# A change to a kernel

A Trainium2 kernel in raw Bass. Each change is traced through the code before it is run; then its result is given, and at the end why.

## The inputs

From the reference program:

~~~python
D_MODEL = 1024
BATCH = 1
SEQ = 1024
DEPTH = 1
HEAD_DIM = 64
N_Q_HEADS = 16
N_KV_HEADS = 4
Q_PER_KV = N_Q_HEADS // N_KV_HEADS
ATTN_WIDTH = N_Q_HEADS * HEAD_DIM
KV_WIDTH = N_KV_HEADS * HEAD_DIM
DILATED_PATTERNS = ((128, 1), (512, 4), (2048, 16))
ATTN_BLOCK = 128
ROPE_THETA = 10000.0
SSM_HEADS = 16
SSM_HEAD_DIM = 64
SSM_WIDTH = SSM_HEADS * SSM_HEAD_DIM
SSM_STATE = 128
SSM_GROUPS = 2
SSM_HEADS_PER_GROUP = SSM_HEADS // SSM_GROUPS
BC_WIDTH = SSM_GROUPS * SSM_STATE
CONV_WIDTH = 4
CONV_CHANNELS = SSM_WIDTH + 2 * BC_WIDTH
SSD_CHUNK = 128
DT_MIN = 0.001
DT_MAX = 0.1
A_INIT_MIN = 1.0
A_INIT_MAX = 16.0
MIX_WIDTH = ATTN_WIDTH + SSM_WIDTH
IN_SPLITS = (
    ATTN_WIDTH,
    ATTN_WIDTH + KV_WIDTH,
    ATTN_WIDTH + 2 * KV_WIDTH,
    ATTN_WIDTH + 2 * KV_WIDTH + CONV_CHANNELS,
    ATTN_WIDTH + 2 * KV_WIDTH + CONV_CHANNELS + SSM_WIDTH,
)
IN_PROJ_COLS = IN_SPLITS[-1] + SSM_HEADS
D_FF = 2816
MACARON_WEIGHT = 0.5
NORM_EPS = 1e-6
~~~

The reference program's inputs, by name, type and shape:

~~~text
x: float32 [1, 1024, 1024]
positions: int32 [1, 1024]
ffn1_pre_norm: float32 [1, 1024]
ffn1_w_gate: float32 [1, 1024, 2816]
ffn1_w_up: float32 [1, 1024, 2816]
ffn1_w_down: float32 [1, 2816, 1024]
ffn1_post_norm: float32 [1, 1024]
mix_pre_norm: float32 [1, 1024]
w_in: float32 [1, 1024, 4112]
conv_w: float32 [1, 4, 1536]
conv_b: float32 [1, 1536]
dt_bias: float32 [1, 16]
a_log: float32 [1, 16]
d_skip: float32 [1, 16]
ssm_norm: float32 [1, 1024]
w_out: float32 [1, 2048, 1024]
mix_post_norm: float32 [1, 1024]
ffn2_pre_norm: float32 [1, 1024]
ffn2_w_gate: float32 [1, 1024, 2816]
ffn2_w_up: float32 [1, 1024, 2816]
ffn2_w_down: float32 [1, 2816, 1024]
ffn2_post_norm: float32 [1, 1024]
~~~

## The kernel

This version passes the check below. Parts that the changes do not touch are left out, as marked.

~~~python
from contextlib import ExitStack
import numpy as np
import concourse.bass as bass
from concourse import mybir
F32 = mybir.dt.float32
FR = mybir.dt.float32r
I32 = mybir.dt.int32
ALU = mybir.AluOpType
ACT = mybir.ActivationFunctionType
P = 128
S = 1024
D = 1024
KT = D // P
HALF = 512
NH2 = S // HALF
FF = 2816
FT = FF // P
FG = FT // 2
HD = 64
HEADS = 16
KVH = 4
CH = S // P
# ... lines 23 to 29 left out
NORM_COLS = {"ffn1_pre": 0, "ffn1_post": 8, "mix_pre": 16, "mix_post": 24, "ffn2_pre": 32, "ffn2_post": 40}
CONVW, CONVB, SSMN, DSK, INVF, EPSC = 48, 96, 108, 116, 124, 125
NCOLS = 126
# ... lines 33 to 41 left out
def build(nc, a):
    with ExitStack() as ctx:
        sems = {}
        def sem(name):
            if name[:3] in ("f1_", "f2_"):
                name = "ff_" + name[3:]
            if name not in sems:
                sems[name] = ctx.enter_context(nc.semaphore(name))
            return sems[name]
        map_base = -(-nc.sbuf_base // 64) * 64
        def at(name, kb, shape, dt=F32):
            return nc.alloc_sbuf_tensor_at(name, shape, dt, offset=map_base + int(kb * KB))
        def wait(eng, name, value):
            if not isinstance(value, int) or value > 0:
                eng.wait_ge(sem(name), value + (FFN_COUNTS[name[3:]] if name[:3] == "f2_" else 0))
        nh = at("norm_hi", 0, [P, KT, S], FR)
        nl = at("norm_lo", 32, [P, KT, S], FR)
# ... lines 59 to 64 left out
        raww = at("raw_tile", 152, [P, KT, P])
        wh = at("tile_hi", 156, [P, 2, KT, P], FR)
        wl = at("tile_lo", 164, [P, 2, KT, P], FR)
# ... lines 68 to 75 left out
        rb = at("rstd_rows", 192, [P, S])
        cos = at("cos", 196, [P, S])
        sin = at("sin", 200, [P, S])
# ... lines 79 to 81 left out
        rot = at("rot", 205.5, [P, P])
        cols = at("cols", 206, [P, NCOLS])
        rc0 = at("rms_col", 206.5, [P, CH])
        rc = at("rstd_col", 206.53125, [P, CH])
        hcols = at("half_post_cols", 206.5625, [P, 48])
        ang = at("angle", 172, [P, S])
        turns = at("turns", 176, [P, S])
        qh = at("q_hi", 64, [P, 2, S], FR)
        ql = at("q_lo", 72, [P, 2, S], FR)
        kh = at("k_hi", 80, [P, S], FR)
        kl = at("k_lo", 84, [P, S], FR)
        vg = at("v_hi_lo", 88, [P, CH, 2, HD], FR)
        pe0 = at("probs_even", 92, [P, 4, 7 * P])
        pe1 = at("probs_odd", 106, [P, 4, 8 * P])
        pth = at("probs_t_hi", 122, [P, 2, 4, P], FR)
        ptl = at("probs_t_lo", 126, [P, 2, 4, P], FR)
        attg = at("att_group", 130, [P, 2, S])
        mask = at("mask", 138, [P, S])
        vall = at("v_all", 142, [P, CH, 256])
        dtr = at("dt_raw", 150, [P, CH, HEADS])
        nmax = at("neg_max", 150.5, [P, 8])
# ... lines 103 to 110 stand in the diff
        xbc = at("xbc", 64, [P, XBC_T, S])
        cv = at("conv_in", 112, [P, 2, S + 4])
        ct = at("conv_out", 121, [P, 2, S])
        zt = at("z_scaled", 129, [P, 2, S])
# ... lines 115 to 133 left out
        psum = ctx.enter_context(nc.psum_tensor("psum", [P, 8, 512], F32))
        def banks(b, n=1):
            return psum[:, b:b + n, :].rearrange("p b n -> p (b n)")
        x1 = nc.dram_tensor("x1_scratch", (KT, P, S), F32).ap()
# ... lines 138 to 140 left out
        cum = nc.dram_tensor("cum_scratch", (P, P), F32).ap()
        def past(t, name):
            per = {"in": 16 * KT // 2, "out": 16 * KT, "a_sq": 2 * KT, "a_sum": 2 * KT}.get(name, KT)
            return per * (int(t[1]) if name in ("hi", "lo", "sq", "sum") else int(t[1]) - 1)
        RSTD = {t: n + 1 for n, t in enumerate(
            ("t0_pre", "t1_post", "t1_pre", "gt0", "gt1", "t2_post", "t2_pre", "t3_post"))}
        def tile_of(ap, n):
            return ap[bass.ds(n, 1)].rearrange("a p ... -> (a p) ...") if not isinstance(n, int) else ap[n]
        block = ctx.enter_context(nc.Block())
        def rstd_pe_cols(pe, ready, value):
            pe.wait_ge(sem(ready), value)
            for c in range(CH):
                mm = pe.matmul(psum[:, 6, c:c + 1], sqs[:, c * P:(c + 1) * P], ones[:, 0:1], start=True, stop=True)
            mm.then_inc(sem("rstd_sum_cols"), 1)
        def rstd_act(act, t, n):
            act.wait_ge(sem("rstd_sum_cols"), RSTD[t])
            act.activation(rc0[:], psum[:, 6, 0:CH], ACT.Sqrt, bias=cols[:, EPSC:EPSC + 1], scale=1.0 / n)\
               .then_inc(sem("rstd_rms"), 1)
            act.wait_ge(sem("rstd_row_mm"), RSTD[t])
            act.copy(rb[:], banks(4, 2)).then_inc(sem("rstd_rb"), 1)
        def rstd_dve(v, t):
            v.wait_ge(sem("rstd_rms"), RSTD[t])
            v.reciprocal(rc[:], rc0[:]).then_inc(sem("rstd_rc"), 1)
            v.wait_ge(sem("rstd_rc"), RSTD[t])
            v.tensor_tensor(diag[:], ident[:].unsqueeze(1).to_broadcast([P, CH, P]),
                            rc[:].unsqueeze(2).to_broadcast([P, CH, P]), ALU.mult).then_inc(sem("rstd_diag"), 1)
        def rstd_pe_rows(pe, t):
            pe.wait_ge(sem("rstd_diag"), RSTD[t])
            for h in range(NH2):
                mm = pe.matmul(banks(4 + h), ones[:], diag[:, 4 * h:4 * h + 4, :].rearrange("p a b -> p (a b)"),
                               start=True, stop=True)
            mm.then_inc(sem("rstd_row_mm"), 1)
        def post_act(act, t, done, base):
            for h in range(NH2):
                for d in range(KT):
                    n = past(t, "a_sq") + h * KT + d
                    wait(act, done, base + h * KT + d + 1)
                    if h or d >= 4:
# ... lines 179 to 195 stand in the diff
                                       in1=nh[:, k, :].bitcast(F32), op0=ALU.mult, op1=ALU.subtract)\
                 .then_inc(sem("turn_lo"), 1)
            for k in range(KT):
                if post is not None:
                    v.wait_ge(sem("rstd_rb"), RSTD[t + "_post"])
                    v.tensor_tensor(acc[:, k, :], acc[:, k, :], rb[:], ALU.mult).then_inc(sem("turn_scaled"), 1)
                    v.wait_ge(sem(f"turn_in{k % 2}"), past(t, "in") + 16 * (k // 2 + 1))
                    v.wait_ge(sem("turn_scaled"), past(t, "scaled") + k + 1)
                    v.scalar_tensor_tensor(out=acc[:, k, :], in0=acc[:, k, :], scalar=post[:, k:k + 1],
# ... lines 205 to 213 stand in the diff
                else:
                    act.wait_ge(sem(f"x_in{k}"), 16)
                act.activation(nh[:, k, :], acc[:, k, :], ACT.Copy, scale=cols[:, pre + k:pre + k + 1])\
                   .then_inc(sem("turn_hi"), 1)
# ... lines 218 to 223 stand in the diff
                if k == 0:
                    g.tensor_copy(sqs[:], sq[:, 0, :]).then_inc(sem("turn_sum"), 1)
                else:
                    g.wait_ge(sem("turn_sum"), past(t, "sum") + k)
                    g.tensor_tensor(sqs[:], sqs[:], sq[:, k % 2, :], ALU.add).then_inc(sem("turn_sum"), 1)
        def ffn_sp(sp, p, wgu, wd, start):
            start(sp)
            sp.dma_start(rawg[:], wgu[0]).then_inc(sem(p + "_gu_in"), 16)
            sp.dma_start(raww[:], wd[0]).then_inc(sem(p + "_d_in"), 16)
# ... lines 233 to 237 left out
        def ffn_pe(pe, p, t):
# ... lines 239 to 243 left out
            def body(i, first):
                for s in range(2):
                    wait(pe, p + "_gu_lo", 2 * i + s + 1)
                    if first and s == 0:
                        for k in range(KT):
                            pe.wait_ge(sem("turn_lo"), past(t, "lo") + k + 1)
                            for h in range(NH2):
                                for m in range(2):
                                    mm = pair(2 * h + m, s, m, k, h)
# ... lines 253 to 267 left out
                        pe.wait_ge(sem("rstd_rb"), RSTD[t + "_pre"])
# ... lines 269 to 282 left out
        def down_dve(v, p, i, first, last=False, t=None, between=None):
# ... lines 284 to 308 left out
        def ffn_act(act, p, t, between):
            def gu_hi(j, s, used):
                wait(act, p + "_gu_in", 16 * j + 16)
                wait(act, p + "_gu_mm", used)
                act.copy(guh[:, s], rawg[:]).then_inc(sem(p + "_gu_hi"), 1)
            def d_hi(j, s, used):
                wait(act, p + "_d_in", 16 * j + 16)
                wait(act, p + "_down_mm", used)
                act.copy(wh[:, s], raww[:]).then_inc(sem(p + "_d_hi"), 1)
            def body(i, more):
                for s in range(2):
                    for h in range(NH2):
# ... lines 321 to 326 left out
                        act.copy(acth[:, s, h * HALF:(h + 1) * HALF], tu[:]).then_inc(sem(p + "_act_hi"), 1)
                    if more:
                        gu_hi(2 * i + 2 + s, s, 4 * i + 2 * s + 2)
# ... lines 330 to 339 stand in the diff
                body(i, True)
            body(FG - 1, False)
            yield
        def ffn_dve(v, p, t, t_next, between):
            def gu_lo(j, s):
                wait(v, p + "_gu_hi", j + 1)
                v.tensor_tensor(gul[:, s], rawg[:], guh[:, s].bitcast(F32), ALU.subtract).then_inc(sem(p + "_gu_lo"), 1)
            def d_lo(j, s):
                wait(v, p + "_d_hi", j + 1)
                v.tensor_tensor(wl[:, s], raww[:], wh[:, s].bitcast(F32), ALU.subtract).then_inc(sem(p + "_d_lo"), 1)
            def body(i, first, more):
                for s in range(2):
                    for h in range(NH2):
# ... lines 353 to 358 left out
                        v.tensor_tensor(tu[:], banks(2 * h + 1), rb[:, x], ALU.mult).then_inc(sem(p + "_up"), 1)
                        wait(v, p + "_up", u + 1)
                        wait(v, p + "_silu", u + 1)
                        v.tensor_tensor(tu[:], ts[:], tu[:], ALU.mult).then_inc(sem(p + "_prod"), 1)
                        wait(v, p + "_act_hi", u + 1)
                        v.tensor_tensor(actl[:, s, x], tu[:], acth[:, s, x].bitcast(F32), ALU.subtract)\
                         .then_inc(sem(p + "_act_lo"), 1)
                    if more and s == 0:
                        gu_lo(2 * i + 2, 0)
                down_dve(v, p, i, first, not more, t_next, (lambda: gu_lo(2 * i + 3, 1)) if more else None)
# ... lines 369 to 378 stand in the diff
            with v.Fori(1, FG - 1) as i:
                body(i, False, True)
            body(FG - 1, False, False)
            yield
        FFN_ACC = 16 * (FG - 1)
# ... lines 384 to 404 left out
        def proj_pe(pe, q, n, slot, bank, gate=None, free=None):
            pe.wait_ge(sem(q + "_w_lo"), n + 1)
            for h in range(NH2):
# ... lines 408 to 410 left out
                for k in range(KT):
                    if gate and h == 0:
                        pe.wait_ge(sem("turn_lo"), past(gate, "lo") + k + 1)
                    pe.matmul(banks(bank + h), wh[:, slot, k, :], nh[:, k, x], start=(k == 0), stop=False)
                    pe.matmul(banks(bank + h), wh[:, slot, k, :], nl[:, k, x], start=False, stop=False)
                    mm = pe.matmul(banks(bank + h), wl[:, slot, k, :], nh[:, k, x], start=False, stop=(k == KT - 1))
                mm.then_inc(sem(q + "_mm"), 1)
        def w_hi(act, q, n, slot, used):
            act.wait_ge(sem(q + "_w_in"), 16 * n + 16)
            wait(act, q + "_mm", used)
            act.copy(wh[:, slot], raww[:]).then_inc(sem(q + "_w_hi"), 1)
        def w_lo(v, q, n, slot):
            v.wait_ge(sem(q + "_w_hi"), n + 1)
            v.tensor_tensor(wl[:, slot], raww[:], wh[:, slot].bitcast(F32), ALU.subtract).then_inc(sem(q + "_w_lo"), 1)
        def w_sp(sp, q, src, count):
            sp.dma_start(raww[:], src[0]).then_inc(sem(q + "_w_in"), 16)
            with sp.Fori(1, count) as n:
# ... lines 428 to 485 stand in the diff
                    pe.matmul(o, qh[b:b + 64, hh // 2, q], kl[b:b + 64, ks], start=False, stop=False)
                    mm = pe.matmul(o, ql[b:b + 64, hh // 2, q], kh[b:b + 64, ks], start=False, stop=True)
                mm.then_inc(sem("at_score"), 1)
            def turn(i, j):
                n = NT * g + cnt(i, j)
                if j == 0:
                    pe.wait_ge(sem("at_norm"), 32 * g + 4 * i + 4)
                wait(pe, "at_t_lo", n - 1)
                for hh in range(4):
                    mm = pe.transpose(psum[:, 4 + cnt(i, j) % 2, hh * P:(hh + 1) * P],
                                      probs(i, hh)[:, j * P:(j + 1) * P], ident[:])
                mm.then_inc(sem("at_t_mm"), 1)
            def values(i, j):
                n = NT * g + cnt(i, j)
# ... lines 500 to 603 stand in the diff
                wait(v, "at_norm", n - 3)
                v.sem_inc(sem("at_softmax_go"), 1)
                v.wait_ge(sem("mask_in"), 16)
                v.tensor_tensor_reduce(probs(i, hh)[:, 0:w], banks(2 * (hh % 2), 2)[:, 0:w], mask[:, S - w:S],
                                       -1.0, 3.0e38, ALU.add, ALU.min, nmax[:, c:c + 1]).then_inc(sem("at_max"), 1)
            def recip(i, hh):
# ... lines 610 to 654 stand in the diff
                    wait(pe, "xz_read", 2 * n - 2)
                proj_pe(pe, "xz", n, s, 2 * s, None, free)
            pe.wait_ge(sem("at_max"), 32 * KVH)
# ... lines 658 to 712 left out
            v.wait_ge(sem("att_out"), 16 * KVH)
# ... lines 714 to 886 left out
                v.wait_ge(sem("rstd_rb"), RSTD[f"gt{g}"])
# ... lines 888 to 914 left out
            pe.wait_ge(sem("rstd_rb"), RSTD["gt0"])
# ... lines 916 to 964 left out
            pe.wait_ge(sem("rstd_rb"), RSTD["gt1"])
# ... lines 966 to 970 left out
        def _(sp):
            sp.dma_start(cols[:], a["cols"]).then_inc(sem("consts_in"), 16)
# ... lines 973 to 979 left out
            sp.dma_start(raww[:], a["d1"][0]).then_inc(sem("f1_d_in"), 16)
            sp.dma_start(sin[:].bitcast(I32), a["pos"]).then_inc(sem("pos_in"), 16)
            with sp.Fori(1, FT) as j:
                wait(sp, "f1_gu_lo", j)
                sp.dma_start(rawg[:], tile_of(a["gu1"], j)).then_inc(sem("f1_gu_in"), 16)
                wait(sp, "f1_d_lo", j)
# ... lines 986 to 1010 stand in the diff
            sp.dma_start(mixed[2 * KVH - 2:2 * KVH].rearrange("t p s -> p t s"), attg[:]).then_inc(sem("att_out"), 16)
            with sp.Fori(1, XBC_T) as n:
                sp.wait_ge(sem("xz_w_lo"), n)
                sp.dma_start(raww[:], tile_of(a["w_xz"], n)).then_inc(sem("xz_w_in"), 16)
            for n in range(Z_T):
                if XBC_T + n < XBC_T + Z_T:
                    sp.wait_ge(sem("xz_w_lo"), XBC_T + n)
                    sp.dma_start(raww[:], a["w_xz"][XBC_T + n]).then_inc(sem("xz_w_in"), 16)
# ... lines 1019 to 1029 left out
            def rows_in(c):
                src = cum[bass.ds(c * HEADS, HEADS)] if not isinstance(c, int) else cum[c * HEADS:(c + 1) * HEADS]
# ... lines 1032 to 1047 left out
            sp.wait_ge(sem("att_out"), 16 * KVH)
# ... lines 1049 to 1052 left out
            sp.wait_ge(sem("turn_out"), past("t2", "out"))
            turn_sp(sp, "t2", x1, x2)
            with sp.Fori(1, FT) as j:
                wait(sp, "f2_gu_lo", j)
                sp.dma_start(rawg[:], tile_of(a["gu2"], j)).then_inc(sem("f2_gu_in"), 16)
                wait(sp, "f2_d_lo", j)
                sp.dma_start(raww[:], tile_of(a["d2"], j)).then_inc(sem("f2_d_in"), 16)
            sp.wait_ge(sem("turn_out"), past("t3", "out"))
            turn_sp(sp, "t3", x2, a["out"])
            sp.wait_ge(sem("turn_out"), past("t3", "out") + 16 * KT)
        @block.tensor
        def _(pe):
            pe.wait_ge(sem("consts_in"), 16 * 5)
# ... lines 1066 to 1074 stand in the diff
            with pe.Fori(1, CH) as c:
                ssd_pe(pe, c)
            gate_pe(pe)
            out_pe(pe)
            rstd_pe_cols(pe, "turn_a_sum", past("t2", "a_sum") + 2 * KT)
            rstd_pe_rows(pe, "t2_post")
            ffn_pe(pe, "f2", "t2")
            rstd_pe_cols(pe, "turn_a_sum", past("t3", "a_sum") + 2 * KT)
            rstd_pe_rows(pe, "t3_post")
# ... lines 1084 to 1099 stand in the diff
            att_act(act, KVH - 1, False, False)
            xz_act(act)
            ssd_prep_act(act)
            ssd_act(act, 0)
            with act.Fori(1, CH) as c:
                ssd_act(act, c)
            gate_act(act)
# ... lines 1107 to 1115 stand in the diff
            rstd_act(act, "t3_post", D)
        @block.vector
        def _(v):
# ... lines 1119 to 1133 stand in the diff
            att_dve(v, KVH - 1, False, False)
            xz_dve(v)
            ssd_prep_dve(v)
            ssd_dve(v, 0)
            with v.Fori(1, CH) as c:
                ssd_dve(v, c)
            v.wait_ge(sem("sd_yt"), CH)
# ... lines 1141 to 1149 stand in the diff
            turn_dve(v, "t3", hcols[:, 40:48], None)
        @block.gpsimd
# ... lines 1152 to 1160 stand in the diff
            turn_pool(g, "t2")
def shape_constants():
    r = np.arange(P)
    ident = np.eye(P)
    tri = (r[:, None] <= r[None, :]) * 1.0
    rot = np.zeros((P, P))
# ... lines 1167 to 1226 left out
~~~

## The check

Each version is built for the chip and then run in the instruction-level simulator with its race detector on. The run must end, and the outputs must be finite and agree with the reference within bounds. A version can fail by a data race, a semaphore race, a deadlock, NaN or inf, wrong values, a read of memory that it has not written, or a refusal by the build. The simulator fills memory that was never written with NaN and refuses most reads of bytes that still belong to an earlier tile.

## Change 1, to the kernel above

~~~diff
--- before.py
+++ after.py
@@ -103,8 +103,8 @@
         den = at("denom", 150.53125, [P, 8])
         rden = at("denom_recip", 150.5625, [P, 8])
         qr = at("q_raw", 172, [P, S])
-        qt = at("q_rotated", 176, [P, S])
-        ovt = at("out_lo_part", 180, [64, HALF])
+        qn = at("q_k_next", 176, [P, 3, S])
+        ovt = at("out_lo_part", 188, [64, HALF])
         vraw = at("v_weights_raw", 92, [P, KT, 272])
         vwh = at("v_weights_hi", 101, [P, KT, 272], FR)
         vwl = at("v_weights_lo", 110, [P, KT, 272], FR)
@@ -179,17 +179,18 @@
                         act.wait_ge(sem("turn_a_sum"), n - 3)
                     act.activation(sqa[:, d % 4, :], acc[:, d, h * HALF:(h + 1) * HALF], ACT.Square)\
                        .then_inc(sem("turn_a_sq"), 1)
-        def turn_sp(sp, t, src, dst):
+        def turn_sp(sp, t, src, dst, after=lambda k: None):
             sp.wait_ge(sem("turn_a_sum"), past(t, "a_sum") + 2 * KT)
             for k in range(KT):
                 if k >= 2:
                     sp.wait_ge(sem("turn_x"), past(t, "x") + k - 1)
                     sp.dma_start(dst[k - 2], acc[:, k - 2, :]).then_inc(sem("turn_out"), 16)
                 sp.dma_start(xs[:, k % 2, :], src[k]).then_inc(sem(f"turn_in{k % 2}"), 16)
+                after(k)
             for k in range(KT - 2, KT):
                 sp.wait_ge(sem("turn_x"), past(t, "x") + k + 1)
                 sp.dma_start(dst[k], acc[:, k, :]).then_inc(sem("turn_out"), 16)
-        def turn_dve(v, t, post, pre):
+        def turn_dve(v, t, post, pre, after=lambda k: None):
             def lo(k):
                 v.wait_ge(sem("turn_hi"), past(t, "hi") + k + 1)
                 v.scalar_tensor_tensor(out=nl[:, k, :], in0=acc[:, k, :], scalar=cols[:, pre + k:pre + k + 1],
@@ -205,9 +206,11 @@
                                            in1=xs[:, k % 2, :], op0=ALU.mult, op1=ALU.add).then_inc(sem("turn_x"), 1)
                 if pre is not None and k >= 1:
                     lo(k - 1)
+                    after(k - 1)
             if pre is not None:
                 lo(KT - 1)
-        def turn_act(act, t, post, pre):
+                after(KT - 1)
+        def turn_act(act, t, post, pre, after=lambda k: None):
             for k in range(KT):
                 if post is not None:
                     act.wait_ge(sem("turn_x"), past(t, "x") + k + 1)
@@ -218,6 +221,7 @@
                 if k >= 2:
                     act.wait_ge(sem("turn_sum"), past(t, "sum") + k - 1)
                 act.activation(sq[:, k % 2, :], acc[:, k, :], ACT.Square).then_inc(sem("turn_sq"), 1)
+                after(k)
         def turn_pool(g, t):
             for k in range(KT):
                 g.wait_ge(sem("turn_sq"), past(t, "sq") + k + 1)
@@ -330,10 +334,8 @@
                 if more:
                     for s in range(2):
                         d_hi(2 * i + 2 + s, s, 16 * i + 16)
-            for s in range(2):
-                gu_hi(s, s, 0)
-                d_hi(s, s, 0)
-            yield
+            yield lambda k: {0: lambda: gu_hi(0, 0, 0), 5: lambda: d_hi(0, 0, 0), 6: lambda: gu_hi(1, 1, 0),
+                             7: lambda: d_hi(1, 1, 0)}.get(k, lambda: None)()
             body(0, True)
             between(act)
             with act.Fori(1, FG - 1) as i:
@@ -369,10 +371,8 @@
                 if more:
                     for s in range(2):
                         d_lo(2 * i + 2 + s, s)
-            for s in range(2):
-                gu_lo(s, s)
-                d_lo(s, s)
-            yield
+            yield lambda k: {0: lambda: gu_lo(0, 0), 5: lambda: d_lo(0, 0), 6: lambda: gu_lo(1, 1),
+                             7: lambda: d_lo(1, 1)}.get(k, lambda: None)()
             v.wait_ge(sem("rstd_rb"), RSTD[t + "_pre"])
             body(0, True, True)
             between(v)
@@ -428,58 +428,88 @@
                 sp.wait_ge(sem(q + "_w_lo"), n)
                 sp.dma_start(raww[:], tile_of(src, n)).then_inc(sem(q + "_w_in"), 16)
         NT = sum(i + 1 for i in range(CH))
+        PIECES_OF_UNIT = (2, 2, 2, 2, 1, 1, 0, 0)
         def cnt(i, j):
             return sum(x + 1 for x in range(i)) + j
-        def events(i):
-            half = (i + 1) // 2
-            nxt = [("score", i + 1, hh) for hh in range(4)] if i + 1 < CH else []
-            blocks = [("block", i, j) for j in range(i + 1)]
-            return nxt[:2] + blocks[:half] + nxt[2:] + blocks[half:]
+        def att_events(more):
+            ev = [("split",)] + [("score", 0, hh) for hh in range(4)]
+            if more:
+                ev += [("w", 0), ("piece", 0), ("w", 1), ("piece", 1)]
+            n = 2
+            for i in range(CH):
+                half = (i + 1) // 2
+                nxt = [("score", i + 1, hh) for hh in range(4)] if i + 1 < CH else []
+                unit = nxt[:2] + [("block", i, j) for j in range(half)] + nxt[2:] + [("block", i, j) for j in range(half, i + 1)]
+                if more:
+                    for x in range(PIECES_OF_UNIT[i]):
+                        unit.insert(min(2 + 3 * x, len(unit)), ("piece", n))
+                        if n == 2:
+                            unit.insert(min(4, len(unit)), ("w", 2))
+                        n += 1
+                if i:
+                    unit.insert(unit.index(("block", i, 0)) + 1, ("end", i - 1))
+                ev += unit
+            return ev
+        FIRST_GROUP = ([("piece", n) for n in range(8)] + [("w", 2)]
+                       + [x for n in range(4) for x in (("v", 2 * n), ("piece", 8 + n), ("v", 2 * n + 1))])
         def probs(i, hh):
             return (pe1 if i % 2 else pe0)[:, hh, :]
-        def att_pe(pe, g, first):
-            for t in range(3):
-                def free(h, t=t):
-                    if t < 2:
-                        wait(pe, "at_max", 32 * g)
-                    else:
-                        wait(pe, "at_t_lo", NT * g)
-                proj_pe(pe, "at", 3 * g + t, t % 2, 2 * t, "t1" if first and t == 0 else None, free)
-                if first and t == 1:
-                    rstd_pe_cols(pe, "turn_sum", past("t1", "sum") + KT)
-                    rstd_pe_rows(pe, "t1_pre")
-                    pe.wait_ge(sem("rstd_rb"), RSTD["t1_pre"])
-            for t in range(3):
-                pe.wait_ge(sem("at_raw"), 6 * g + 2 * t + 2)
-                if t == 0:
-                    wait(pe, "at_ov_add", 16 * g)
-                    if first:
-                        pe.wait_ge(sem("rstd_rms"), RSTD["t1_pre"])
-                else:
-                    pe.wait_ge(sem("at_sin"), 3 * g + t)
-                for h in range(NH2):
-                    mm = pe.matmul(banks(6 + h), rot[:], qr[:, h * HALF:(h + 1) * HALF], start=True, stop=True)
-                mm.then_inc(sem("at_rot"), 1)
-            if first:
+        def piece_pe(pe, g, n, inc=1):
+            t, rotated, h = n // 4, n % 4 >= 2, n % 2
+            x = slice(h * HALF, (h + 1) * HALF)
+            wait(pe, "pj_read", 12 * g + n)
+            if rotated:
+                mm = pe.matmul(banks(7), rot[:], qr[:, x], start=True, stop=True)
+            else:
+                pe.wait_ge(sem("at_w_lo"), 3 * g + t + 1)
+                for k in range(KT):
+                    pe.matmul(banks(7), wh[:, t % 2, k, :], nh[:, k, x], start=(k == 0), stop=False)
+                    pe.matmul(banks(7), wh[:, t % 2, k, :], nl[:, k, x], start=False, stop=False)
+                    mm = pe.matmul(banks(7), wl[:, t % 2, k, :], nh[:, k, x], start=False, stop=(k == KT - 1))
+            mm.then_inc(sem("pj_mm"), inc)
+        def first_group_pe(pe):
+            pe.wait_ge(sem("at_w_lo"), 2)
+            for k in range(KT):
+                pe.wait_ge(sem("turn_lo"), past("t1", "lo") + k + 1)
+                for t in range(2):
+                    for h in range(NH2):
+                        x = slice(h * HALF, (h + 1) * HALF)
+                        o = banks(2 * t + h)
+                        pe.matmul(o, wh[:, t, k, :], nh[:, k, x], start=(k == 0), stop=False)
+                        pe.matmul(o, wh[:, t, k, :], nl[:, k, x], start=False, stop=False)
+                        mm = pe.matmul(o, wl[:, t, k, :], nh[:, k, x], start=False, stop=(k == KT - 1))
+            mm.then_inc(sem("pj_mm"), 2)
+            rstd_pe_cols(pe, "turn_sum", past("t1", "sum") + KT)
+            rstd_pe_rows(pe, "t1_pre")
+            for e in FIRST_GROUP:
+                if e[0] == "v":
+                    v_pe(pe, e[1])
+                elif e[0] == "piece" and e[1] not in (0, 1, 4, 5):
+                    piece_pe(pe, 0, e[1], 3 if e[1] == 3 else 1)
+        def v_pe(pe, c):
+            if c == 0:
                 pe.wait_ge(sem("v_w_lo"), 1)
-                for c in range(CH):
-                    if c >= 4:
-                        pe.wait_ge(sem("v_read"), 2 * (c - 3))
-                    x = slice(c * P, (c + 1) * P)
-                    for k in range(KT):
-                        o = psum[:, c % 4, 0:272]
-                        pe.matmul(o, nh[:, k, x], vwh[:, k, :], start=(k == 0), stop=False)
-                        pe.matmul(o, nh[:, k, x], vwl[:, k, :], start=False, stop=False)
-                        mm = pe.matmul(o, nl[:, k, x], vwh[:, k, :], start=False, stop=(k == KT - 1))
-                    mm.then_inc(sem("v_mm"), 1)
+                pe.wait_ge(sem("rstd_rb"), RSTD["t1_pre"])
+            if c >= 2:
+                pe.wait_ge(sem("v_read"), 2 * (c - 1))
+            x = slice(c * P, (c + 1) * P)
+            o = psum[:, 4 + c % 2, 0:272]
+            for k in range(KT):
+                pe.matmul(o, nh[:, k, x], vwh[:, k, :], start=(k == 0), stop=False)
+                pe.matmul(o, nh[:, k, x], vwl[:, k, :], start=False, stop=False)
+                mm = pe.matmul(o, nl[:, k, x], vwh[:, k, :], start=False, stop=(k == KT - 1))
+            mm.then_inc(sem("v_mm"), 1)
+        def att_pe(pe, g, first, more):
             def score(i, hh):
                 n = 32 * g + 4 * i + hh
-                if first and i == 0 and hh < 2:
-                    pe.wait_ge(sem("v_read"), 2 * CH)
+                if i == 0 and hh == 0:
+                    pe.wait_ge(sem("at_qk_lo"), 3 * g + 3)
+                    if first:
+                        pe.wait_ge(sem("v_read"), 2 * CH)
                 wait(pe, "at_max", n - 1)
                 b, w = 64 * (hh % 2), (i + 1) * P
                 for c in range(0, w, 512):
-                    o = psum[:, 2 * (n % 2 if isinstance(n, int) else hh % 2) + c // 512, 0:min(512, w - c)]
+                    o = psum[:, 2 * (hh % 2) + c // 512, 0:min(512, w - c)]
                     q = slice(i * P, (i + 1) * P)
                     ks = slice(c, min(c + 512, w))
                     pe.matmul(o, qh[b:b + 64, hh // 2, q], kh[b:b + 64, ks], start=True, stop=False)
@@ -500,104 +530,111 @@
                 s = cnt(i, j) % 2
                 pe.wait_ge(sem("at_t_lo"), n + 1)
                 if j == 0:
-                    wait(pe, "at_ov_add", 2 * (8 * g + i - 1))
+                    wait(pe, "at_ov_add", 2 * (8 * g + i))
                     pe.wait_ge(sem("at_v_lo"), g + 1)
-                pe.matmul(banks(6 + i % 2), vg[:, j].rearrange("p a d -> p (a d)"),
-                          pth[:, s].rearrange("p a d -> p (a d)"), start=(j == 0), stop=False)
-                pe.matmul(banks(6 + i % 2), vg[:, j].rearrange("p a d -> p (a d)"),
-                          ptl[:, s].rearrange("p a d -> p (a d)"), start=False, stop=(j == i))\
+                v_hl = vg[:, j].rearrange("p a d -> p (a d)")
+                pe.matmul(banks(6), v_hl, pth[:, s].rearrange("p a d -> p (a d)"), start=(j == 0), stop=False)
+                pe.matmul(banks(6), v_hl, ptl[:, s].rearrange("p a d -> p (a d)"), start=False, stop=(j == i))\
                   .then_inc(sem("at_pv"), 1)
-            pe.wait_ge(sem("at_qk_lo"), 3 * g + 3)
-            for hh in range(4):
-                score(0, hh)
             last = None
-            for i in range(CH):
-                for kind, x, y in events(i):
-                    if kind == "score":
-                        score(x, y)
-                    else:
-                        turn(x, y)
-                        if last:
-                            values(*last)
-                        last = (x, y)
+            for e in att_events(more):
+                if e[0] == "score":
+                    score(e[1], e[2])
+                elif e[0] == "piece":
+                    piece_pe(pe, g + 1, e[1])
+                elif e[0] == "block":
+                    turn(e[1], e[2])
+                    if last:
+                        values(*last)
+                    last = e[1:]
             values(*last)
+        def att_w_hi(act, g, t):
+            used = 12 * g + 2 if t == 2 else 12 * (g - 1) + (10 if t == 0 else 6)
+            act.wait_ge(sem("at_w_in"), 16 * (3 * g + t) + 16)
+            wait(act, "pj_mm", used)
+            act.copy(wh[:, t % 2], raww[:]).then_inc(sem("at_w_hi"), 1)
+        def first_group_act(act):
+            act.wait_ge(sem("v_in"), 16)
+            act.copy(vwh[:], vraw[:]).then_inc(sem("v_w_hi"), 1)
+            att_w_hi(act, 0, 2)
         def att_act(act, g, first, more):
-            w_hi(act, "at", 3 * g + 2, 0, 6 * g + 2)
-            if first:
-                rstd_act(act, "t1_pre", D)
-                act.wait_ge(sem("v_in"), 16)
-                act.copy(vwh[:], vraw[:]).then_inc(sem("v_w_hi"), 1)
-            for t in range(3):
-                act.wait_ge(sem("at_sum"), 3 * g + t + 1)
-                o = qh[:, t, :] if t < 2 else kh[:]
-                act.copy(o, qt[:]).then_inc(sem("at_qk_hi"), 1)
-            if more:
-                w_hi(act, "at", 3 * g + 3, 0, 6 * g + 6)
-                w_hi(act, "at", 3 * g + 4, 1, 6 * g + 6)
-            if first:
-                act.wait_ge(sem("v_read"), 2 * CH)
-            wait(act, "at_pv", NT * g)
-            act.copy(vg[:, :, 0, :], vall[:, :, bass.ds(g * HD, HD)]).then_inc(sem("at_v_hi"), 1)
             def soft(i, hh):
                 n, c = 32 * g + 4 * i + hh, 4 * (i % 2) + hh
                 act.wait_ge(sem("at_max"), n + 1)
                 pr = probs(i, hh)[:, 0:(i + 1) * P]
                 act.activation(pr, pr, ACT.Exp, bias=nmax[:, c:c + 1], scale=-1.0, accum_out=den[:, c:c + 1])\
                    .then_inc(sem("at_exp"), 1)
-            for hh in range(4):
-                soft(0, hh)
-            for i in range(CH):
-                for kind, x, y in events(i):
-                    if kind == "score":
-                        soft(x, y)
-                    else:
-                        n, s = NT * g + cnt(x, y), cnt(x, y) % 2
-                        act.wait_ge(sem("at_t_mm"), n + 1)
-                        wait(act, "at_pv", n - 1)
-                        act.copy(pth[:, s].rearrange("p a d -> p (a d)"), banks(4 + s)).then_inc(sem("at_t_hi"), 1)
-                act.wait_ge(sem("at_pv"), NT * g + cnt(i, i) + 1)
-                wait(act, "at_ov_add", 2 * (8 * g + i))
-                act.copy(ovt[:], psum[64:128, 6 + i % 2, :]).then_inc(sem("at_ov_lo"), 1)
+            for e in att_events(more):
+                if e[0] == "split":
+                    act.wait_ge(sem("at_sum"), 6 * g + 6)
+                    wait(act, "at_score", 32 * g)
+                    if first:
+                        act.wait_ge(sem("turn_out"), past("t2", "out"))
+                    for t in (2, 0, 1):
+                        act.copy(qh[:, t, :] if t < 2 else kh[:], qn[:, t, :]).then_inc(sem("at_qk_hi"), 1)
+                    if first:
+                        act.wait_ge(sem("v_read"), 2 * CH)
+                    wait(act, "at_pv", NT * g)
+                    act.copy(vg[:, :, 0, :], vall[:, :, bass.ds(g * HD, HD)]).then_inc(sem("at_v_hi"), 1)
+                elif e[0] == "score":
+                    soft(e[1], e[2])
+                elif e[0] == "w":
+                    att_w_hi(act, g + 1, e[1])
+                elif e[0] == "block":
+                    n, s = NT * g + cnt(*e[1:]), cnt(*e[1:]) % 2
+                    act.wait_ge(sem("at_t_mm"), n + 1)
+                    wait(act, "at_pv", n - 1)
+                    act.copy(pth[:, s].rearrange("p a d -> p (a d)"), banks(4 + s)).then_inc(sem("at_t_hi"), 1)
+                elif e[0] == "end":
+                    unit_end_act(act, g, e[1])
+            unit_end_act(act, g, CH - 1)
+        def unit_end_act(act, g, i):
+            act.wait_ge(sem("at_pv"), NT * g + cnt(i, i) + 1)
+            wait(act, "at_ov_add", 2 * (8 * g + i))
+            act.copy(ovt[:], psum[64:128, 6, :]).then_inc(sem("at_ov_lo"), 1)
+        def unit_end_dve(v, g, i):
+            v.wait_ge(sem("at_ov_lo"), 8 * g + i + 1)
+            if i == 0:
+                wait(v, "att_out", 16 * g)
+            for par in range(2):
+                ov = psum[0:64, 6, :].rearrange("p (t a q) -> p t a q", t=2, a=2)[:, :, par, :]
+                tv = ovt[:].rearrange("p (t a q) -> p t a q", t=2, a=2)[:, :, par, :]
+                v.tensor_tensor(attg[64 * par:64 * par + 64, :, i * P:(i + 1) * P], ov, tv, ALU.add)\
+                 .then_inc(sem("at_ov_add"), 1)
+        def piece_dve(v, g, n, bank=7):
+            t, rotated, h = n // 4, n % 4 >= 2, n % 2
+            x = slice(h * HALF, (h + 1) * HALF)
+            m = 2 * (3 * g + t)
+            v.wait_ge(sem("pj_mm"), 12 * g + n + 1)
+            if rotated:
+                v.wait_ge(sem("at_cos"), m + h + 1)
+                v.tensor_tensor(qr[:, x], banks(bank), sin[:, x], ALU.mult).then_inc(sem("pj_read"), 1)
+                v.wait_ge(sem("pj_read"), 12 * g + n + 1)
+                v.tensor_tensor(qn[:, t, x], qn[:, t, x], qr[:, x], ALU.add).then_inc(sem("at_sum"), 1)
+            else:
+                wait(v, "at_sum", m)
+                v.scalar_tensor_tensor(out=qr[:, x], in0=banks(bank), scalar=0.125 if t < 2 else 1.0,
+                                       in1=rb[:, x], op0=ALU.mult, op1=ALU.mult).then_inc(sem("pj_read"), 1)
+        def first_group_dve(v):
+            rstd_dve(v, "t1_pre")
+            v.wait_ge(sem("v_w_hi"), 1)
+            v.tensor_tensor(vwl[:], vraw[:], vwh[:].bitcast(F32), ALU.subtract).then_inc(sem("v_w_lo"), 1)
+            v.wait_ge(sem("rstd_rb"), RSTD["t1_pre"])
+            for e in FIRST_GROUP:
+                if e[0] == "w":
+                    w_lo(v, "at", 2, 0)
+                elif e[0] == "piece":
+                    n = e[1]
+                    piece_dve(v, 0, n, {0: 0, 1: 1, 4: 2, 5: 3}.get(n, 7))
+                else:
+                    c = e[1]
+                    v.wait_ge(sem("v_mm"), c + 1)
+                    o = psum[:, 4 + c % 2, :]
+                    v.tensor_scalar(vall[:, c, :], o[:, 0:256], rc[:, c:c + 1], None, ALU.mult)\
+                     .then_inc(sem("v_read"), 1)
+                    v.tensor_scalar(dtr[:, c, :], o[:, 256:272], rc[:, c:c + 1], None, ALU.mult)\
+                     .then_inc(sem("v_read"), 1)
         def att_dve(v, g, first, more):
-            w_lo(v, "at", 3 * g + 2, 0)
-            if first:
-                rstd_dve(v, "t1_pre")
-                v.wait_ge(sem("rstd_rb"), RSTD["t1_pre"])
-            for t in range(3):
-                n = 3 * g + t
-                for h in range(NH2):
-                    x = slice(h * HALF, (h + 1) * HALF)
-                    v.wait_ge(sem("at_mm"), 2 * n + h + 1)
-                    wait(v, "at_rot", n)
-                    wait(v, "at_sum", n)
-                    v.scalar_tensor_tensor(out=qr[:, x], in0=banks(2 * t + h), scalar=0.125 if t < 2 else 1.0,
-                                           in1=rb[:, x], op0=ALU.mult, op1=ALU.mult).then_inc(sem("at_raw"), 1)
-                v.wait_ge(sem("at_raw"), 2 * n + 2)
-                wait(v, "at_qk_lo", n)
-                v.tensor_tensor(qt[:], qr[:], cos[:], ALU.mult).then_inc(sem("at_cos"), 1)
-                v.wait_ge(sem("at_rot"), n + 1)
-                v.wait_ge(sem("at_cos"), n + 1)
-                v.tensor_tensor(qr[:], banks(6, 2), sin[:], ALU.mult).then_inc(sem("at_sin"), 1)
-                v.wait_ge(sem("at_sin"), n + 1)
-                v.tensor_tensor(qt[:], qt[:], qr[:], ALU.add).then_inc(sem("at_sum"), 1)
-                v.wait_ge(sem("at_qk_hi"), n + 1)
-                ho, lo = (qh[:, t, :], ql[:, t, :]) if t < 2 else (kh[:], kl[:])
-                v.tensor_tensor(lo, qt[:], ho.bitcast(F32), ALU.subtract).then_inc(sem("at_qk_lo"), 1)
-            if first:
-                v.wait_ge(sem("v_w_hi"), 1)
-                v.tensor_tensor(vwl[:], vraw[:], vwh[:].bitcast(F32), ALU.subtract).then_inc(sem("v_w_lo"), 1)
-                for c in range(CH):
-                    v.wait_ge(sem("v_mm"), c + 1)
-                    v.tensor_scalar(vall[:, c, :], psum[:, c % 4, 0:256], rc[:, c:c + 1], None, ALU.mult)\
-                     .then_inc(sem("v_read"), 1)
-                    v.tensor_scalar(dtr[:, c, :], psum[:, c % 4, 256:272], rc[:, c:c + 1], None, ALU.mult)\
-                     .then_inc(sem("v_read"), 1)
-            if more:
-                w_lo(v, "at", 3 * g + 3, 0)
-                w_lo(v, "at", 3 * g + 4, 1)
-            v.wait_ge(sem("at_v_hi"), g + 1)
-            v.tensor_tensor(vg[:, :, 1, :], vall[:, :, bass.ds(g * HD, HD)], vg[:, :, 0, :].bitcast(F32), ALU.subtract)\
-             .then_inc(sem("at_v_lo"), 1)
             def soft(i, hh):
                 n, c, w = 32 * g + 4 * i + hh, 4 * (i % 2) + hh, (i + 1) * P
                 v.wait_ge(sem("at_score"), n + 1)
@@ -610,45 +647,56 @@
                 n, c = 32 * g + 4 * i + hh, 4 * (i % 2) + hh
                 v.wait_ge(sem("at_exp"), n + 1)
                 v.reciprocal(rden[:, c:c + 1], den[:, c:c + 1]).then_inc(sem("at_rden"), 1)
-            for hh in range(4):
-                soft(0, hh)
-            for hh in range(4):
-                recip(0, hh)
-            for i in range(CH):
-                todo = []
-                for kind, x, y in events(i):
-                    if kind == "score":
-                        soft(x, y)
-                        todo.append((x, y))
-                    else:
-                        for z in todo:
-                            recip(*z)
-                        todo = []
-                        n, s = NT * g + cnt(x, y), cnt(x, y) % 2
-                        v.wait_ge(sem("at_t_hi"), n + 1)
-                        v.tensor_tensor(ptl[:, s].rearrange("p a d -> p (a d)"), banks(4 + s),
-                                        pth[:, s].rearrange("p a d -> p (a d)").bitcast(F32), ALU.subtract)\
-                         .then_inc(sem("at_t_lo"), 1)
-                for z in todo:
-                    recip(*z)
-                v.wait_ge(sem("at_ov_lo"), 8 * g + i + 1)
-                if i == 0:
-                    wait(v, "att_out", 16 * g)
-                for par in range(2):
-                    ov = psum[0:64, 6 + i % 2, :].rearrange("p (t a q) -> p t a q", t=2, a=2)[:, :, par, :]
-                    tv = ovt[:].rearrange("p (t a q) -> p t a q", t=2, a=2)[:, :, par, :]
-                    v.tensor_tensor(attg[64 * par:64 * par + 64, :, i * P:(i + 1) * P], ov, tv, ALU.add)\
-                     .then_inc(sem("at_ov_add"), 1)
-        def att_pool(gp, g):
+            todo = []
+            for e in att_events(more):
+                if e[0] == "score":
+                    soft(e[1], e[2])
+                    todo.append(e[1:])
+                    continue
+                if e[0] != "w":
+                    for z in todo:
+                        recip(*z)
+                    todo = []
+                if e[0] == "split":
+                    for m, t in enumerate((2, 0, 1)):
+                        v.wait_ge(sem("at_qk_hi"), 3 * g + m + 1)
+                        ho, lo = (qh[:, t, :], ql[:, t, :]) if t < 2 else (kh[:], kl[:])
+                        v.tensor_tensor(lo, qn[:, t, :], ho.bitcast(F32), ALU.subtract).then_inc(sem("at_qk_lo"), 1)
+                    v.wait_ge(sem("at_v_hi"), g + 1)
+                    v.tensor_tensor(vg[:, :, 1, :], vall[:, :, bass.ds(g * HD, HD)], vg[:, :, 0, :].bitcast(F32),
+                                    ALU.subtract).then_inc(sem("at_v_lo"), 1)
+                elif e[0] == "w":
+                    w_lo(v, "at", 3 * (g + 1) + e[1], e[1] % 2)
+                elif e[0] == "piece":
+                    piece_dve(v, g + 1, e[1])
+                elif e[0] == "block":
+                    n, s = NT * g + cnt(*e[1:]), cnt(*e[1:]) % 2
+                    v.wait_ge(sem("at_t_hi"), n + 1)
+                    v.tensor_tensor(ptl[:, s].rearrange("p a d -> p (a d)"), banks(4 + s),
+                                    pth[:, s].rearrange("p a d -> p (a d)").bitcast(F32), ALU.subtract)\
+                     .then_inc(sem("at_t_lo"), 1)
+                elif e[0] == "end":
+                    unit_end_dve(v, g, e[1])
+            unit_end_dve(v, g, CH - 1)
+        def piece_pool(gp, g, n):
+            t, h = n // 4, n % 2
+            if n % 4 < 2:
+                x = slice(h * HALF, (h + 1) * HALF)
+                gp.wait_ge(sem("pj_read"), 12 * g + n + 1)
+                wait(gp, "at_qk_lo", 3 * g)
+                gp.tensor_tensor(qn[:, t, x], qr[:, x], cos[:, x], ALU.mult).then_inc(sem("at_cos"), 1)
+        def att_pool(gp, g, more):
             def norm(i, hh):
                 n, c = 32 * g + 4 * i + hh, 4 * (i % 2) + hh
                 gp.wait_ge(sem("at_rden"), n + 1)
                 gp.sem_inc(sem("at_norm_go"), 1)
                 pr = probs(i, hh)[:, 0:(i + 1) * P]
                 gp.tensor_scalar(pr, pr, rden[:, c:c + 1], 1.0, ALU.mult, ALU.mult).then_inc(sem("at_norm"), 1)
-            for i in range(CH):
-                for hh in range(4):
-                    norm(i, hh)
+            for e in att_events(more):
+                if e[0] == "score":
+                    norm(e[1], e[2])
+                elif e[0] == "piece":
+                    piece_pool(gp, g + 1, e[1])
         def xz_pe(pe):
             def tile(n, s):
                 def free(h):
@@ -986,25 +1034,24 @@
                 sp.dma_start(raww[:], tile_of(a["d1"], j)).then_inc(sem("f1_d_in"), 16)
             wait(sp, "f1_d_lo", FT)
             sp.dma_start(raww[:], a["w_att"][0]).then_inc(sem("at_w_in"), 16)
-            turn_sp(sp, "t1", a["x"], x1)
-            wait(sp, "f1_gu_mm", 4 * FG)
+            def second_tile(k):
+                if k == 3:
+                    sp.wait_ge(sem("at_w_lo"), 1)
+                    sp.dma_start(raww[:], a["w_att"][1]).then_inc(sem("at_w_in"), 16)
+            turn_sp(sp, "t1", a["x"], x1, second_tile)
             sp.wait_ge(sem("turn_out"), past("t2", "out"))
             sp.wait_ge(sem("turn_lo"), past("t2", "lo"))
             sp.wait_ge(sem("turn_sq"), past("t2", "sq"))
             sp.dma_start(vraw[:], a["w_v"]).then_inc(sem("v_in"), 16)
             sp.dma_start(mask[:], a["mask"]).then_inc(sem("mask_in"), 16)
-            sp.wait_ge(sem("at_w_lo"), 1)
-            sp.dma_start(raww[:], a["w_att"][1]).then_inc(sem("at_w_in"), 16)
             sp.wait_ge(sem("at_w_lo"), 2)
             sp.dma_start(raww[:], a["w_att"][2]).then_inc(sem("at_w_in"), 16)
             with sp.Fori(0, KVH - 1) as g:
-                for t in range(2):
+                for t in range(3):
                     sp.wait_ge(sem("at_w_lo"), 3 * g + 3 + t)
                     sp.dma_start(raww[:], tile_of(a["w_att"], 3 * g + 3 + t)).then_inc(sem("at_w_in"), 16)
                 sp.wait_ge(sem("at_ov_add"), 16 * g + 16)
                 sp.dma_start(mixed[bass.ds(2 * g, 2)].rearrange("t p s -> p t s"), attg[:]).then_inc(sem("att_out"), 16)
-                sp.wait_ge(sem("at_w_lo"), 3 * g + 5)
-                sp.dma_start(raww[:], tile_of(a["w_att"], 3 * g + 5)).then_inc(sem("at_w_in"), 16)
             sp.wait_ge(sem("at_w_lo"), 3 * KVH)
             sp.dma_start(raww[:], a["w_xz"][0]).then_inc(sem("xz_w_in"), 16)
             sp.wait_ge(sem("at_ov_add"), 16 * KVH)
@@ -1066,9 +1113,11 @@
             ffn_pe(pe, "f1", "t0")
             rstd_pe_cols(pe, "turn_a_sum", past("t1", "a_sum") + 2 * KT)
             rstd_pe_rows(pe, "t1_post")
-            att_pe(pe, 0, True)
-            with pe.Fori(1, KVH) as g:
-                att_pe(pe, g, False)
+            first_group_pe(pe)
+            att_pe(pe, 0, True, True)
+            with pe.Fori(1, KVH - 1) as g:
+                att_pe(pe, g, False, True)
+            att_pe(pe, KVH - 1, False, False)
             xz_pe(pe)
             ssd_prep_pe(pe)
             ssd_pe(pe, 0)
@@ -1084,16 +1133,15 @@
         @block.scalar
         def _(act):
             act.wait_ge(sem("consts_in"), 16 * 5)
-            turn_act(act, "t0", None, NORM_COLS["ffn1_pre"])
             f = ffn_act(act, "f1", "t0", rope_tables_act)
-            next(f)
+            turn_act(act, "t0", None, NORM_COLS["ffn1_pre"], next(f))
             rstd_act(act, "t0_pre", D)
             next(f)
             post_act(act, "t1", "f1_acc", FFN_ACC)
             rstd_act(act, "t1_post", D)
-            turn_act(act, "t1", True, NORM_COLS["mix_pre"])
-            w_hi(act, "at", 0, 0, 0)
-            w_hi(act, "at", 1, 1, 0)
+            turn_act(act, "t1", True, NORM_COLS["mix_pre"], lambda k: att_w_hi(act, 0, k) if k < 2 else None)
+            rstd_act(act, "t1_pre", D)
+            first_group_act(act)
             att_act(act, 0, True, True)
             with act.Fori(1, KVH - 1) as g:
                 att_act(act, g, False, True)
@@ -1107,9 +1155,8 @@
             out_act(act)
             post_act(act, "t2", "wo_acc", WO_ACC)
             rstd_act(act, "t2_post", D)
-            turn_act(act, "t2", True, NORM_COLS["ffn2_pre"])
             f = ffn_act(act, "f2", "t2", lambda act: None)
-            next(f)
+            turn_act(act, "t2", True, NORM_COLS["ffn2_pre"], next(f))
             rstd_act(act, "t2_pre", D)
             next(f)
             post_act(act, "t3", "f2_acc", FFN_ACC)
@@ -1119,15 +1166,13 @@
             v.wait_ge(sem("consts_in"), 16 * 5)
             v.tensor_scalar(hcols[:], cols[:, 0:48], 0.5, None, ALU.mult).then_inc(sem("half_cols"), 1)
             v.wait_ge(sem("half_cols"), 1)
-            turn_dve(v, "t0", None, NORM_COLS["ffn1_pre"])
             f = ffn_dve(v, "f1", "t0", "t1", rope_tables_dve)
-            next(f)
+            turn_dve(v, "t0", None, NORM_COLS["ffn1_pre"], next(f))
             rstd_dve(v, "t0_pre")
             next(f)
             rstd_dve(v, "t1_post")
-            turn_dve(v, "t1", hcols[:, 8:16], NORM_COLS["mix_pre"])
-            w_lo(v, "at", 0, 0)
-            w_lo(v, "at", 1, 1)
+            turn_dve(v, "t1", hcols[:, 8:16], NORM_COLS["mix_pre"], lambda k: w_lo(v, "at", k, k) if k < 2 else None)
+            first_group_dve(v)
             att_dve(v, 0, True, True)
             with v.Fori(1, KVH - 1) as g:
                 att_dve(v, g, False, True)
@@ -1141,9 +1186,8 @@
             gate_dve(v)
             out_dve(v)
             rstd_dve(v, "t2_post")
-            turn_dve(v, "t2", cols[:, 24:32], NORM_COLS["ffn2_pre"])
             f = ffn_dve(v, "f2", "t2", "t3", lambda v: None)
-            next(f)
+            turn_dve(v, "t2", cols[:, 24:32], NORM_COLS["ffn2_pre"], next(f))
             rstd_dve(v, "t2_pre")
             next(f)
             rstd_dve(v, "t3_post")
@@ -1152,9 +1196,12 @@
         def _(g):
             turn_pool(g, "t0")
             turn_pool(g, "t1")
-            att_pool(g, 0)
-            with g.Fori(1, KVH) as i:
-                att_pool(g, i)
+            for n in range(12):
+                piece_pool(g, 0, n)
+            att_pool(g, 0, True)
+            with g.Fori(1, KVH - 1) as i:
+                att_pool(g, i, True)
+            att_pool(g, KVH - 1, False)
             ssd_pool(g, 0)
             with g.Fori(1, CH) as c:
                 ssd_pool(g, c)
~~~

### Trace

1. Hunks in order.
- Layout: `qt` becomes `qn` `[P, 3, S]` at 176–188 KB; `ovt` moves to 188.
- `turn_sp`, `turn_dve`, `turn_act`: gain an `after(k)` hook.
- `ffn_act`, `ffn_dve`: the first weight splits become hooks at k = 0, 5, 6, 7.
- Attention: `events` becomes `att_events(more)`. Projections become 12 pieces per group through bank 7, with `pj_mm`, `pj_read`, `at_cos`, `at_sum`. Output accumulation uses bank 6 only. A first-group prologue is added on PE, ACT and DVE, and a cosine multiply on GpSimd.
- SP: the `w_att` tile loads move, and one wait on `f1_gu_mm` goes.
- Engine programs: the last group is peeled with `more=False` on PE and Pool too.

2. Hooks, t0: can they stall? ACT `after(0)` splits gu 0; DVE runs `gu_lo(0, 0)` after `lo(0)` at k=1, and SP then loads gu 1. At k=5 `d_hi`/`d_lo` release raww for d 1, which k=7 needs. For t2, SP loads gu 1 only after `turn_sp` ends, which needs `turn_x` of k=7. DVE issues that `turn_x` before `lo(6)` and `after(6)`, so no cycle. The loads of gu2[0] and d2[0] are in left-out lines.

3. t1 with `second_tile`: ACT blocks in `after(1)` on `at_w_in` 32. SP issues that DMA at k=3, after `turn_x` 2 and `at_w_lo` 1. DVE passes `turn_x` 2 at k=1, and `w_lo` 0 follows `lo(0)` in the same trip. DVE's own `after(1)` comes at k=2, later than both. Closed.

4. Removed `wait(sp, "f1_gu_mm", 4 * FG)`: what protects the `vraw` and `mask` DMAs? `turn_sp` t1 begins at `turn_a_sum`, whose `post_act` squares wait on `f1_acc`, at the end of the FFN accumulation. The Trainium skill's TensorE page says matmuls start and complete in program order, so the gate/up matmuls ahead of the last down matmuls are finished too. The remaining `turn_out`, `turn_lo` and `turn_sq` waits cover acc.

5. First group counts. `first_group_pe` adds 2 to `pj_mm`; piece 2 makes 3; piece 3 adds 3, making 6; pieces 6 and 7 make 8; pieces 8–11 make 12. DVE pieces 0, 1, 4, 5 read banks 0–3 at `pj_mm` 1, 2, 5, 6, each covered. `qr` half 0 is rewritten at piece 2 after `at_cos` 1 (Pool has read it) and `pj_mm` 3 (PE has read it). At piece 4 it is rewritten after `at_sum` 2. `vwh`/`vwl` have writers before PE's `v_w_lo` wait. Chunk c reuses bank 4 + c % 2 after `v_read` 2(c−1). Banks 4 and 5 had held the rstd rows, and `rstd_rb` orders their read.

6. `qn`'s first write is Pool's piece 0 after `pj_read` 1, itself after `rstd_rb`. Whatever the t1 square-and-sum chain held there has been consumed by then, because its sums feed that rstd. Exact neighbours at 180–192 are in left-out lines. Across groups, `wait(gp, "at_qk_lo", 3 * g)` with g+1 passed in orders ACT's and DVE's reads of `qn` before the next write, since DVE's subtraction waits on each `at_qk_hi`.

7. Weights in a `more=True` group: `att_w_hi(g+1, 0)` needs `pj_mm` 12g+10, which covers pieces 8 and 9 of group g in slot 0. t=1 needs 12g+6, and t=2 needs 12(g+1)+2. SP waits `at_w_lo` 3g+3+t before each raww load. These meet.

8. Bank 6 alone: `("end", i-1)` sits after `("block", i, 0)`. PE issues `values(i-1, i-1)` within that block event, ACT copies to `ovt`, and DVE adds. `values(i, 0)` comes at the next block and waits `at_ov_add` 2(8g+i). For i=1, g=0 that is 2, supplied by unit 0's end. Closed.

9. DVE softmax against the deferred reciprocals, `more=True`: `soft(i, hh)` has `wait(v, "at_norm", n - 3)`, so `soft(1, 0)` with n = 32g+4 needs `at_norm` 32g+1, the norm of (0, 0). That norm waits `at_rden` 32g+1, from `recip(0, 0)`. The list begins split, four scores, w0, piece 0, w1, piece 1. At piece 0 DVE drains `todo`, emitting `recip` for (0, 0..3) before `soft(1, 0)`. Units 1 to 7 have a piece or block that drains the list in time: (1, 2) and (1, 3) drain at block (0, 0) before `soft(2, 0)`.

10. Same question with `more=False`: where are `recip(0, *)` emitted? `att_events(False)` adds no "w" or "piece". For i=0, `half` is 0, so the unit is score (1,0), (1,1), (1,2), (1,3), block (0,0), and `if i:` adds no end. The full start is split, score (0,0..3), score (1,0..3), block (0,0). In `att_dve` a score event runs `soft`, appends to `todo` and does `continue`; only a non-score event reaches `recip`. The removed code had `for hh in range(4): recip(0, hh)` before the unit loop, and nothing stands in its place here.

11. Numbers for `att_dve(v, KVH - 1, False, False)`, g=3. After groups 0–2, `at_rden` = `at_norm` = 96. DVE issues soft n=96..99; their waits, `at_norm` 93..96, are met. Next `soft(1, 0)`, n=100, waits `at_norm` 97. Pool's `norm(0, 0)` waits `at_rden` 97. The increment to 97 is `recip(0, 0)`, queued on DVE behind this wait, at block (0, 0). Does anything else raise `at_rden` or `at_norm`? In the printed code only `recip` and `norm` do. DVE and Pool wait on each other for ever; PE then starves on `at_max` and ACT too.

12. Is anything earlier certain to fail? Group 0's split waits `turn_out` 128 before overwriting low SBUF, and first scores wait `v_read` 16. `vraw`, `vwh`, `vwl` lie under `pe0`/`pe1`, and probs are written only after `at_score`, behind the v matmuls in PE order. The new operands look legal: Pool's cosine multiply has SBUF operands only, and each added DVE op reads one PSUM tensor.

13. Weighing: the printed handoffs of groups 0–2 close. The last group's missing reciprocal drain does not depend on schedule, since both waits are fixed by queue order. The forecast is a deadlock on DVE at `at_norm` 97, as a stopped simulation.

Verdict before the run: it deadlocks (chance of passing: 3 in 100).

### Result

The version deadlocked.

~~~text
DeadlockException: Deadlock detected!
simulate(): machine quiescent with 25 timeline(s) still parked — deadlock:
  core 0 I-10060: parked on SemWait { wait: SyncWait { sync_type: semaphore, id: 234, ant_name: Some("at_rden"), wait_mode: sem_ge_imm, wait_value: Some(97), wait_reg: None }, receive_overhead_ns: 8 }
  core 0 I-260: parked on SemWait { wait: SyncWait { sync_type: semaphore, id: 125, ant_name: Some("at_ov_add"), wait_mode: sem_ge_imm, wait_value: Some(64), wait_reg: None }, receive_overhead_ns: 0 }
  core 0 I-3128: parked on SemWait { wait: SyncWait { sync_type: semaphore, id: 165, ant_name: Some("at_max"), wait_mode: sem_ge_imm, wait_value: Some(101), wait_reg: None }, receive_overhead_ns: 29 }
  core 0 I-5874: parked on SemWait { wait: SyncWait { sync_type: semaphore, id: 165, ant_name: Some("at_max"), wait_mode: sem_ge_imm, wait_value: Some(101), wait_reg: None }, receive_overhead_ns: 8 }
[cut]
~~~

## Trying a fix

Steps 10 and 11 found this fault. The message, cut before any `at_norm` line, shows Pool's `norm(0, 0)` parked on `at_rden` 97; `at_max` 101 fits PE and ACT. A repair must emit `recip(0, 0)` to `recip(0, 3)` before `soft(1, 0)`; the score branch can drain there.

~~~diff
--- before.py
+++ after.py
@@ -653,5 +653,6 @@
                     soft(e[1], e[2])
                     todo.append(e[1:])
-                    continue
+                    if e[1:] != (0, 3):
+                        continue
                 if e[0] != "w":
                     for z in todo:
~~~

After `soft(0, 3)` the event now falls through to the drain, so `at_rden` reaches 97 to 100 before `soft(1, 0)` waits on `at_norm` 97. `soft(2, 0)` needs 101, drained at block (0, 0). With `more=True` the reciprocals only move ahead of `w_lo`, and every count stays the same. The main risk lies behind group 3: the handoff to the xz phase, partly in left-out lines, was never completed. A pass is likely. Chance of passing: 85 in 100.

The patched version passed the check.

The patched version passed, so group 3 and the phases after it now run; it was not run on a chip. The patch cures the fault: `soft(1, 0)` now finds its supplier ahead of it on DVE. The try asked for more than is needed when it said that all four reciprocals must come before `soft(1, 0)`. That wait, `at_norm` 97, needs only `recip(0, 0)`; by `wait(v, "at_norm", n - 3)` each `recip(0, hh)` has to precede only `soft(1, hh)`. Draining all four at `(0, 3)` is sufficient. The forecast's risk in the xz handoff rested partly on left-out lines.

## Why change 1 failed

The deciding rule, taken from the code, is that a wait must not precede, in one queue, any instruction on which its supplier depends, directly or through another engine: here Pool's `norm(0, 0)` raises `at_norm`, and it needs DVE's `recip(0, 0)`. Before the change, `for hh in range(4): recip(0, hh)` ahead of the unit loop kept it for every group. The Trainium skill's PSUM page calls the VectorE queue strict FIFO, so a chip would hang too (not run).

The trace in hindsight. The forecast was right, and steps 10 and 11 decided it. Step 9 is false in "`(1, 2)` and `(1, 3)` drain at block (0, 0)": with `more=True`, unit 0 is score (1,0), (1,1), piece 2, score (1,2), w 2, piece 3, score (1,3), block (0,0), so (1, 2) drains at piece 3. Its conclusion stands. Step 12 is false in "each added DVE op reads one PSUM tensor": the `qn` plus `qr` add reads none. Step 1 is too broad in "12 pieces per group through bank 7": group 0's pieces 0, 1, 4 and 5 go through banks 0 to 3, as step 5 says. Steps 2 and 6 touch left-out lines and say so. The deadlock showed only that groups 0 to 2 got through the attention handoffs; the pass of the patched version adds the last group and what follows it.

To carry over. When explicit calls are replaced by a deferred list flushed by certain events, write out the event order for every flag value, the last peeled group included, and check that each flush precedes the wait that needs it on the same queue.
